# A change to a kernel

A Trainium2 kernel in Tile. Each change is traced through the code before it is run; then its result is given, and at the end why.

## The inputs

From the reference program:

~~~python
D_MODEL = 1024
BATCH = 1
SEQ = 128
DEPTH = 2
DEC_BATCH = 1
DEC_SEQ = 512
PAST_LEN = 128
GRID_W = 64
EPS = 1e-6
GATE_FLOOR = 1e-30
GDN_HEADS = 4
GDN_DK = 64
GDN_DV = 64
GDN_CONV = 5
GDN_CHUNK = 64
GDN_QK = GDN_HEADS * GDN_DK
GDN_W = GDN_HEADS * GDN_DV
GDN_CONV_CH = 2 * GDN_QK + GDN_W
HG_HEADS = 4
HG_DK = 64
HG_DV = 64
HG_CHUNK = 64
HG_QK = HG_HEADS * HG_DK
HG_W = HG_HEADS * HG_DV
MLA_HEADS = 4
MLA_Q_RANK = 384
MLA_KV_RANK = 256
MLA_NOPE = 128
MLA_ROPE = 64
MLA_DV = 128
MLA_QK = MLA_NOPE + MLA_ROPE
MLA_W = MLA_HEADS * MLA_DV
ROPE_BASE = 10000.0
Q_BLOCK = 128
MIX_W = GDN_W + HG_W + MLA_W
IN_SIZES = (GDN_QK, GDN_QK, GDN_W, GDN_W, 2 * GDN_HEADS, 2 * GDN_HEADS,
            HG_QK, HG_W, 2 * HG_QK, HG_W,
            MLA_Q_RANK, MLA_KV_RANK, MLA_ROPE)
IN_DIM = sum(IN_SIZES)
D_FF = -(-8 * D_MODEL // (3 * 256)) * 256
kernel_name = 'hybrid_gdn_hgrn2_mla_diffusion_step'
F32 = jnp.float32
~~~

The reference program's inputs, by name, type and shape:

~~~text
x_prompt: float32 [1, 128, 1024]
x_sample: float32 [1, 512, 1024]
cache_mla_ckv: float32 [1, 2, 128, 256]
cache_mla_krope: float32 [1, 2, 128, 64]
state_gdn: float32 [1, 2, 2, 4, 64, 64]
state_hgrn: float32 [1, 2, 2, 4, 64, 64]
c: float32 [1, 1024]
c_ctx: float32 [1024]
w_ada: float32 [2, 1024, 6144]
b_ada: float32 [2, 6144]
g_pre_mix: float32 [2, 1024]
g_post_mix: float32 [2, 1024]
g_pre_ffn: float32 [2, 1024]
g_post_ffn: float32 [2, 1024]
w_in: float32 [2, 1024, 3024]
w_out: float32 [2, 1024, 1024]
gdn_conv_w: float32 [2, 768, 5]
gdn_a_log: float32 [2, 2, 4]
gdn_dt_bias: float32 [2, 2, 4]
gdn_norm_w: float32 [2, 64]
hgrn_lb: float32 [2, 256]
hgrn_norm_w: float32 [2, 64]
mla_q_norm_w: float32 [2, 384]
mla_w_uq: float32 [2, 384, 768]
mla_kv_norm_w: float32 [2, 256]
mla_w_ukv: float32 [2, 256, 1024]
w_ffn_in: float32 [2, 1024, 5632]
w_ffn_out: float32 [2, 2816, 1024]
~~~

## The kernel

This version passes the check below. Parts that the changes do not touch are left out, as marked.

~~~python
import math
from contextlib import ExitStack
import numpy as np
import concourse.bass as bass
import concourse.tile as tile
from concourse import mybir
F32 = mybir.dt.float32
F32R = mybir.dt.float32r
U32 = mybir.dt.uint32
AF = mybir.ActivationFunctionType
ALU = mybir.AluOpType
AX = mybir.AxisListType
L = 2
D = 1024
KD = 8
TS, TP, TC = 512, 128, 128
NT = TS + TP
HALF = NT // 2
NC = NT // 64
NCS = TS // 64
NFF = 22
EPS = 1e-6
FLOOR = 1e-30
HALVES = ((0, HALF), (HALF, NT), (HALF, TS), (TS, NT))
SEGS = (((0, HALF, 0),), ((HALF, TS, 0), (TS, NT, 1)), ((HALF, TS, 0),), ((TS, NT, 1),))
BASE = (0, HALF, HALF, HALF)
WHOLE = tuple(enumerate(HALVES[:2]))
def local(piece):
    a, b = HALVES[piece]
    return slice(a - BASE[piece], b - BASE[piece])
QSCALE = 192 ** -0.5
HP = (slice(0, 64), slice(64, 128))
BUFS = {"h": 8, "r": 12, "w0": 7, "w1": 7}
NRAW = 7
NSPLIT = 3
WK = 4
SCRATCH = 4096
EPRI = 40000
WPRI = 20000
ORDER = "g0 g1 i0|2*e0 i1+L0|2*m0+e1 P0|f0 a0|m1+f1"
ALAG, BLAG = 3, 1
NSP, NFILL, NPACE = 6, 8, 8
AD0, AD1 = 7, 3
UTAGS = ("w1", "w1", "w1", "h", "h", "r", "r", "r")
SPRI = 5000
NKEEP = 6
GR = (1, 2), (1, 2)
MPRI = 8000
HPRI = 0
KPRI = 0
CPRI = 8000
T_Q, T_K, T_V, T_Z = 0, 1, 2, 3
W_AB = 8
FIRST = ((W_AB, ("g0", "g1")), (T_V, ("g0", "g1")))
W_HG = 9
W_CQ = 19
W_CKV = 22
N_WIN = 24
V_GPM, V_GOM, V_GPF, V_GOF, V_BADA = 0, 8, 16, 24, 32
V_CONV, V_GNW, V_HNW, V_QNW, V_KNW = 80, 110, 111, 112, 115
V_ALOG, V_DT = 117, 121
NVEC = 125
C_ID, C_OBD, C_L, C_U, C_GM, C_LU = 0, 128, 256, 512, 640, 1024
C_SEL, C_PERM, C_DUP = 1152, 1168, 1296
NCST = 1552
def shape_constants():
# ... lines 67 to 69 left out
    same = (p[:, None] // 64) == (p[None, :] // 64)
# ... lines 71 to 79 left out
    for n, b in enumerate((2, 4, 8, 16, 32)):
        blk = (r // (2 * b)) == (q // (2 * b))
        lo = blk & ((r // b) % 2 == 1) & ((q // b) % 2 == 0)
        up = blk & ((r // b) % 2 == 0) & ((q // b) % 2 == 1)
        c[:, C_GM + (n + 1) * 64:C_GM + (n + 2) * 64] = lo | up
        if b == 16:
            c[:, C_LU:C_LU + 64] = lo
            c[:, C_LU + 64:C_LU + 128] = up
    for hp in range(2):
# ... lines 89 to 99 left out
def rope_tables():
    rows = TS // 64
    row = np.repeat(np.arange(rows, dtype=np.float32), 64)
    col = np.tile(np.arange(64, dtype=np.float32), rows)
# ... lines 104 to 109 left out
    st = sn[:, f // 32, f % 16].T * np.where((f // 16) % 2 == 0, -1.0, 1.0)[:, None]
# ... lines 111 to 114 left out
def gview(arr, g):
    return arr[:, g, 0:NCS] if g < 2 else arr[:, :, NCS:NC]
def pview(t, g):
    if g < 2:
        return t.rearrange("p (c t) -> p c t", t=64)
    return t[:, 0:256].rearrange("p (d c t) -> p d c t", d=2, t=64)
def flat3(ap):
    return ap.rearrange("p c t -> p (c t)")
def all_mask(m):
    return m.unsqueeze(2).to_broadcast([128, 2, NC, 64])
def all_scal(s):
    return s.unsqueeze(3).to_broadcast([128, 2, NC, 64])
def units(g):
    if g < 2:
        return [(g, c, c * 64) for c in range(NCS)]
    return [(d, NCS + c, (d * 2 + c) * 64) for d in range(2) for c in range(NC - NCS)]
def two(ap, i0, i1):
    st = i1 - i0
    if st > 0:
        return ap[:, i0:i1 + 1:st]
    return ap[:, i0:(i1 - 1 if i1 > 0 else None):st]
class Builder:
    def __init__(self, ctx, tc, I, O, dbg=None):
        self.tc, self.nc, self.I, self.O = tc, tc.nc, I, O
        self.dbg = dbg
        mk = lambda n, **k: ctx.enter_context(tc.tile_pool(name=n, bufs=1, **k))
# ... lines 141 to 150 left out
    def nm(self, s):
        self.uid += 1
        return f"{s}_{self.uid}"
    def blk(self, shape, dt=F32, tag=None):
        tag = tag or self.btag
        return self.rp.tile(list(shape), dt, tag=tag, name=self.nm(tag), bufs=BUFS[tag])
    def use(self, ptag, btag):
        self.ptag, self.btag = ptag, btag
    def small(self, tag, shape, bufs=1, dt=F32):
        return self.sp.tile(shape, dt, tag=tag, name=self.nm(tag), bufs=bufs)
    def ps(self, shape=(128, 512), tag=None):
        tag = tag or self.ptag
        if tag == "g":
            self.alt = 1 - getattr(self, "alt", 0)
            tag = f"g{self.alt}"
        return self.pp.tile(list(shape), F32, tag=tag, name=self.nm("m"), bufs=2)
    def tap(self, name, ap):
        if self.dbg is not None:
            self.dbg(self.nc, name, ap)
    def setup(self):
        nc, I = self.nc, self.I
        nc.scalar.preload_act_table_set("natural_log_exp_and_others")
        ct = self.small("ct", [128, KD, 2])
        nc.sync.dma_start(out=ct, in_=I["cT"])
        self.cst = self.cp.tile([128, NCST], F32, name="cst")
        nc.sync.dma_start(out=self.cst[:, 0:C_OBD], in_=I["cst"][:, 0:C_OBD])
        self.vec = self.cp.tile([128, L, NVEC], F32, name="vec")
        nc.sync.dma_start(out=self.vec, in_=I["vecs"])
        c = self.cst
        self.ident = c[:, C_ID:C_ID + 128]
        self.obd = c[:, C_OBD:C_OBD + 128]
        self.Lm = c[:, C_L:C_L + 256].rearrange("p (d j) -> p d j", d=2)
        self.U = c[:, C_U:C_U + 128].rearrange("p (d j) -> p d j", d=2)
        self.GM = c[:, C_GM:C_GM + 384].rearrange("p (b j) -> p b j", b=6)
        self.lo16, self.up16 = c[:, C_LU:C_LU + 64], c[:, C_LU + 64:C_LU + 128]
        self.sel = c[:, C_SEL:C_SEL + 16].rearrange("p (h j) -> p h j", h=2)
        self.perm = c[:, C_PERM:C_PERM + 128]
        self.dup = c[:, C_DUP:C_DUP + 256].rearrange("p (r j) -> p r j", r=2)
        self.onesD = self.cp.tile([128, 128], F32, name="onesD")
        nc.vector.memset(self.onesD, 1.0 / D)
        self.epst = self.cp.tile([128, 1], F32, name="epst")
        nc.vector.memset(self.epst, EPS)
        self.onet = self.cp.tile([128, 1], F32, name="onet")
        nc.vector.memset(self.onet, 1.0)
        self.drP = [self.dp.tile([8, 2 * NC, 16, 16], F32, name=f"drP{i}") for i in range(2)]
        self.drT = [self.dp.tile([8, 2 * NC, 16, 16], F32, name=f"drT{i}") for i in range(2)]
        self.xd = [self.dp.tile([128, KD, NT], F32, name=f"xd{i}") for i in range(3)]
        self.mods, self.mod = {}, {}
        e = self.small("ce", [128, KD, 2])
        self.ex(e, ct, AF.Exp, scale=-1.0)
        nc.vector.tensor_scalar_add(e, e, 1.0)
        nc.vector.reciprocal(e, e)
        self.sc = self.cp.tile([128, KD, 32], F32, name="silu_c")
        nc.vector.memset(self.sc, 0.0)
        nc.vector.tensor_tensor(out=self.sc[:, :, 0:2], in0=ct, in1=e, op=ALU.mult)
        lb = self.small("lbe", [128, L, 2])
        nc.sync.dma_start(out=lb, in_=I["lb"])
        mxl = self.small("lbm", [128, 2])
        nc.vector.tensor_tensor(out=mxl, in0=lb[:, 0], in1=lb[:, 1], op=ALU.max)
        for l in range(L):
            nc.vector.tensor_tensor(out=lb[:, l], in0=lb[:, l], in1=mxl, op=ALU.subtract)
        self.ex(lb, lb, AF.Exp)
        sm = self.small("lbs", [128, 2])
        nc.vector.tensor_tensor(out=sm, in0=lb[:, 0], in1=lb[:, 1], op=ALU.add)
        nc.vector.reciprocal(sm, sm)
        self.lb = self.cp.tile([128, L, 2], F32, name="lbounds")
        self.lb1 = self.cp.tile([128, L, 2], F32, name="lbounds1")
        g = self.small("lbg", [128, L, 2])
        for l in range(L):
            nc.vector.tensor_tensor(out=g[:, l], in0=lb[:, l], in1=sm, op=ALU.mult)
        nc.vector.tensor_tensor(out=g[:, 1], in0=g[:, 0], in1=g[:, 1], op=ALU.add)
        for l in range(L):
            nc.vector.tensor_tensor(out=self.lb[:, l], in0=g[:, l], in1=g[:, 0], op=ALU.subtract)
        nc.vector.tensor_scalar(out=self.lb1, in0=self.lb, scalar1=-1.0, scalar2=1.0, op0=ALU.mult, op1=ALU.add)
    def ada(self, l, groups, tag, btag, depth):
        nc, I = self.nc, self.I
        ring = [self.blk([128, 2, 512], tag=btag) for _ in range(depth)]
        unit = 0
        if l not in self.mods:
            self.mods[l] = self.small("mods", [128, 48, 2], bufs=2)
        mods = self.mods[l]
        for ng in groups:
            acc = self.ps(tag=tag)
            for k in range(KD):
                for j in range(4):
                    raw = ring[unit // 2 % depth][:, unit % 2]
                    unit += 1
                    nc.sync.dma_start(out=raw, in_=I["w_ada"][l, ng, k, j])
                    nc.tensor.matmul(acc[32 * j:32 * j + 32, :], lhsT=self.sc[:, k, :], rhs=raw,
                                     start=(k == 0), stop=(k == KD - 1), tile_position=(0, 32 * j))
                    if j % 2 or k + 1 < KD:
                        yield
            row = ring[unit // 2 % depth][:, unit % 2]
            unit += 1
            nc.scalar.activation(row, acc, AF.Copy)
            tp = self.ps(tag=tag)
            for b in range(4):
                nc.tensor.transpose(tp[:, b * 128:(b + 1) * 128], row[:, b * 128:(b + 1) * 128], self.ident)
            tpv = tp.rearrange("p (b j r) -> p b j r", b=4, j=4)
            for b in range(4):
                mv = mods[:, ng * 16:(ng + 1) * 16].rearrange("p (j b) s -> p j b s", b=4)[:, :, b]
                bv = self.vec[:, l, V_BADA + ng * 16:V_BADA + (ng + 1) * 16].rearrange("p (j b) -> p j b", b=4)[:, :, b]
                nc.vector.tensor_tensor(out=mv, in0=tpv[:, b, :, 0:2],
                                        in1=bv.unsqueeze(2).to_broadcast([128, 4, 2]), op=ALU.add)
            self.ada_end(l, ng)
    def start(self, xs, tag, btag, depth):
        nc, I = self.nc, self.I
# ... lines 258 to 262 left out
        for f in range(2):
# ... lines 264 to 280 left out
            G = self.small("mg", [128, 4, 2], bufs=2)
# ... lines 282 to 286 left out
        cr = self.cp.tile([128, 384], F32R, name="cstr")
# ... lines 288 to 291 left out
    def ada_end(self, l, ng):
        nc = self.nc
        mods = self.mods[l]
        def gv(off):
            return self.vec[:, l, off:off + 8].unsqueeze(2).to_broadcast([128, 8, 2])
        def gain(nme, sc, off):
            t = self.small(nme, [128, 8, 2], bufs=2)
            nc.vector.tensor_scalar_add(t, sc, 1.0)
            nc.vector.tensor_tensor(out=t, in0=t, in1=gv(off), op=ALU.mult)
            return t
        def gate(nme, gt, off):
            t = self.small(nme, [128, 8, 2], bufs=2)
            nc.vector.tensor_tensor(out=t, in0=gt, in1=gv(off), op=ALU.mult)
            return t
# ... lines 306 to 312 left out
        if ng == 2:
            m["G2"] = gain("G2", mods[:, 32:40], V_GPF)
            m["P2"] = gate("P2", mods[:, 40:48], V_GOF)
    def ex(self, dst, src, f, **kw):
        i = self.nc.scalar.activation(dst, src, f, **kw)
        if self.tab is not None:
            self.after(i, self.tab)
        self.exps.append(i)
        return i
    def silu(self, dst, src, wait=True):
        i = self.nc.scalar.activation(dst, src, AF.Silu)
        for e in self.exps if wait else ():
            self.after(i, e)
        self.silus.append(i)
        return i
    def retable(self):
        self.tab = self.nc.scalar.preload_act_table_set("natural_log_exp_and_others")
        for e in self.silus:
            self.after(self.tab, e)
        self.exps, self.silus = [], []
    def after(self, inst, earlier):
        dep = mybir.DependencyInfo(mybir.DependencyClass.NoSync, mybir.DependencyReason.DATA)
        self.tc.add_manual_dep(inst.ins, earlier.ins.name, dep, reason="activation table order")
    def rstd_from(self, dst, src, scale=1.0):
        self.ex(dst, src, AF.Ln, bias=self.epst, scale=scale)
        self.ex(dst, dst, AF.Exp, scale=-0.5)
    def stat(self, btag):
        return self.blk([128, 4, HALF], tag=btag)
    def stat_add(self, st, src, k, sl=slice(0, HALF)):
        nc = self.nc
        t = st[:, 1 + k % 2, sl] if k else st[:, 0, sl]
        nc.scalar.activation(t, src, AF.Square)
        if k:
            nc.vector.tensor_tensor(out=st[:, 0, sl], in0=st[:, 0, sl], in1=t, op=ALU.add)
    def stat_end(self, st, tag, sl=slice(0, HALF)):
        ps = self.ps((128, sl.stop - sl.start), tag)
        self.nc.tensor.matmul(ps, lhsT=self.onesD, rhs=st[:, 0, sl], start=True, stop=True)
        rs = st[:, 3, sl]
        self.rstd_from(rs, ps)
        return rs
    def wide(self, btag, dt=F32):
        ts = [self.blk([128, 4, HALF], dt, btag) for _ in range(2)]
        return lambda k: ts[k // 4][:, k % 4]
    def x_load(self, src, half, btag):
        a, b = HALVES[half]
        ts = [self.blk([128, 4, HALF], tag=btag) for _ in range(2)]
        for g in range(2):
            self.nc.sync.dma_start(out=ts[g], in_=src[:, 4 * g:4 * g + 4, a:b])
        return ts, (lambda k: ts[k // 4][:, k % 4])
    def x_store(self, dst, half, ts):
        a, b = HALVES[half]
        for g in range(2):
            self.nc.sync.dma_start(out=dst[:, 4 * g:4 * g + 4, a:b], in_=ts[g])
    def unit(self, x, half, tag, btag):
        st = self.stat(btag)
        for k in range(KD):
            self.stat_add(st, x(k), k)
        rs = self.stat_end(st, tag)
        for k in range(KD):
            self.nc.vector.tensor_tensor(out=x(k), in0=x(k), in1=rs, op=ALU.mult)
    def modulate(self, x, h, G, sh, half, k0):
        nc = self.nc
        h0 = HALVES[half][0]
        for i in range(4):
            xk, hk, lk = x(k0 + i), h[0](k0 + i), h[1](k0 + i)
            for (a, b, s) in SEGS[half]:
                v, hi = xk[:, a - h0:b - h0], hk[:, a - h0:b - h0]
                nc.scalar.activation(hi, v, AF.Identity, bias=sh[:, i, s:s + 1], scale=G[:, i, s:s + 1])
                nc.vector.tensor_scalar(out=v, in0=v, scalar1=G[:, i, s:s + 1], scalar2=sh[:, i, s:s + 1], op0=ALU.mult, op1=ALU.add)
            nc.vector.tensor_tensor(out=lk, in0=xk, in1=hk.bitcast(F32), op=ALU.subtract)
    def norm_mod(self, x, st, G, sh, half, tag):
        nc = self.nc
        rs = self.stat_end(st, tag)
        hi_, lo_ = self.wide("h", F32R), self.wide("h", F32R)
        h0 = HALVES[half][0]
        for k in range(KD):
            u = self.small("u", [128, HALF], bufs=2)
            for (a, b, s) in SEGS[half]:
                a, b = a - h0, b - h0
                nc.vector.scalar_tensor_tensor(out=u[:, a:b], in0=x(k)[:, a:b], scalar=G[:, k, s:s + 1],
                                               in1=rs[:, a:b], op0=ALU.mult, op1=ALU.mult)
            for (a, b, s) in SEGS[half]:
                a, b = a - h0, b - h0
                hi, lo = hi_(k)[:, a:b], lo_(k)[:, a:b]
                nc.scalar.activation(hi, u[:, a:b], AF.Identity, bias=sh[:, k, s:s + 1])
                nc.vector.scalar_tensor_tensor(out=lo, in0=u[:, a:b], scalar=sh[:, k, s:s + 1],
                                               in1=hi.bitcast(F32), op0=ALU.add, op1=ALU.subtract)
        return hi_, lo_
    def norm_quads(self, ts, st, G, sh, half, tag, own):
        nc = self.nc
        rs = self.stat_end(st, tag)
        h0 = HALVES[half][0]
        parts = []
        for g in range(2):
            for i in range(4):
                k = 4 * g + i
                for (a, b, s) in SEGS[half]:
                    v = ts[g][:, i, a - h0:b - h0]
                    nc.vector.scalar_tensor_tensor(out=v, in0=v, scalar=G[:, k, s:s + 1], in1=rs[:, a - h0:b - h0],
                                                   op0=ALU.mult, op1=ALU.mult)
                    nc.scalar.activation(v, v, AF.Identity, bias=sh[:, k, s:s + 1])
            parts.append(self.quad(ts[g], "h"))
        return parts
    def quad(self, src, btag):
        hi, lo = self.blk([128, 4, HALF], F32R, btag), self.blk([128, 4, HALF], F32R, btag)
        self.split(hi, lo, src)
        return hi, lo
    def combine(self, t0, t1, tags):
        nc = self.nc
        (a11, a12), (a21, a22) = t0, t1
        op = lambda o, a, b, f=ALU.subtract: nc.vector.tensor_tensor(out=o, in0=a, in1=b, op=f)
        op(a22, a21, a22)
        n1 = self.quad(a22, tags[0])
        op(a21, a11, a21)
        op(a11, a22, a11)
        n2 = self.quad(a11, tags[1])
        n3 = self.quad(a21, tags[2])
        op(a12, a12, a11, ALU.add)
        return n1, n2, n3, self.quad(a12, tags[3])
    def seven(self, l, n, A, u, prev, tmp):
        nc = self.nc
        W = self.I["w_ffi"]
        A11, A12, A22, n1, n2, n3, s4 = A
        with self.tc.high_priority(offset=WPRI):
            raw = []
            for j, g in ((0, 0), (1, 0), (1, 1), (0, 1)):
                r = self.wp.tile([128, WK * 128], F32, tag="raw", name=self.nm("raw"), bufs=NRAW)
                nc.sync.dma_start(out=r.rearrange("p (k n) -> p k n", n=128), in_=W[l, 2 * n + j][:, 4 * g:4 * g + 4])
                raw.append(r)
        b0, b1, b2, b3 = raw
        def operand(r):
            wh = self.wp.tile([128, WK, 128], F32R, tag="wh", name=self.nm("wh"), bufs=NSPLIT)
            wl = self.wp.tile([128, WK, 128], F32R, tag="wl", name=self.nm("wl"), bufs=NSPLIT)
            self.split(wh, wl, r.rearrange("p (k n) -> p k n", n=128))
            return wh, wl
        def add(o, a, b):
            nc.vector.tensor_tensor(out=o, in0=a, in1=b, op=ALU.add)
        def product(ps, a, w, first):
            i = 0
            for e, f in ((0, 0), (0, 1), (1, 0)):
                for k in range(4):
                    nc.tensor.matmul(ps, lhsT=w[e][:, k], rhs=a[f][:, k], start=first and i == 0, stop=i == 11,
                                     skip_group_check=not first)
                    i += 1
        ps = lambda t: self.pp.tile([128, HALF], F32, tag=t, name=self.nm("g"), bufs=2)
        first = lambda: self.tc.high_priority(offset=EPRI)
        weight = lambda: self.tc.high_priority(offset=WPRI)
        X, Z, Wp = ps("g0"), ps("g1"), ps("c1")
# ... lines 461 to 463 left out
        with first():
            nc.scalar.activation(tmp[:, 0], X, AF.Copy)
        with weight():
            add(b0, b0, b1)
            t1 = operand(b0)
        product(Z, n1, t1, True)
        with first():
            nc.scalar.activation(tmp[:, 2], Z, AF.Copy)
        if prev is not None:
            prev()
        with weight():
            add(b0, b0, b2)
            t2 = operand(b0)
        product(X, n2, t2, False)
        with first():
            nc.scalar.activation(tmp[:, 1], X, AF.Copy)
        with weight():
            w21 = operand(b3)
        product(Wp, A12, w21, True)
        with first():
            nc.vector.tensor_tensor(out=tmp[:, 0], in0=tmp[:, 0], in1=Wp, op=ALU.add)
        self.silu(tmp[:, 0], tmp[:, 0], False)
        with weight():
            w22 = operand(b2)
            add(b1, b1, b2)
        product(Z, s4, w22, False)
        with first():
            nc.vector.tensor_tensor(out=tmp[:, 1], in0=Z, in1=tmp[:, 1], op=ALU.subtract)
        nc.vector.tensor_tensor(out=u[:, 0:HALF], in0=tmp[:, 0], in1=tmp[:, 1], op=ALU.mult)
        with weight():
            t3 = operand(b1)
            add(b0, b0, b3)
        product(X, n3, t3, False)
        with first():
            nc.vector.tensor_tensor(out=tmp[:, 2], in0=tmp[:, 2], in1=X, op=ALU.subtract)
        def last():
            with weight():
                t4 = operand(b0)
            product(X, A22, t4, False)
            self.silu(tmp[:, 3], X, False)
            nc.vector.tensor_tensor(out=u[:, HALF:NT], in0=tmp[:, 3], in1=tmp[:, 2], op=ALU.mult)
        return last
    def post_norm(self, x, y, st, P, piece, tag, nxt=None):
        nc = self.nc
        sl = local(piece)
        rs = self.stat_end(st, tag, sl)
        for k in range(KD):
            for (a, b, s) in SEGS[piece]:
                v = y(k)[:, a - BASE[piece]:b - BASE[piece]]
                nc.vector.scalar_tensor_tensor(out=v, in0=v, scalar=P[:, k, s:s + 1], in1=st[:, 3, a - BASE[piece]:b - BASE[piece]],
                                               op0=ALU.mult, op1=ALU.mult)
            nc.vector.tensor_tensor(out=x(k)[:, sl], in0=x(k)[:, sl], in1=y(k)[:, sl], op=ALU.add)
            if nxt is not None:
                self.stat_add(nxt, x(k), k)
    def split(self, hi, lo, src):
        self.nc.scalar.activation(hi, src, AF.Copy)
        self.nc.vector.tensor_tensor(out=lo, in0=src, in1=hi.bitcast(F32), op=ALU.subtract)
    def weights(self, dram, nk, keep=None, again=False):
        nc = self.nc
        with self.tc.high_priority(offset=WPRI):
            raw = self.wp.tile([128, WK * 128], F32, tag="raw", name=self.nm("raw"), bufs=NRAW)
            wh = self.wp.tile([128, WK, 128], F32R, tag="wh", name=self.nm("wh"), bufs=NSPLIT)
            wl = keep if keep is not None else self.wp.tile([128, WK, 128], F32R, tag="wl", name=self.nm("wl"), bufs=NSPLIT)
            r3 = raw.rearrange("p (k n) -> p k n", n=128)
            nc.sync.dma_start(out=r3[:, :nk], in_=dram)
            if again:
                nc.scalar.activation(wh[:, :nk], r3[:, :nk], AF.Copy)
            else:
                self.split(wh[:, :nk], wl[:, :nk], r3[:, :nk])
        return wh, wl
    def gemm_acc(self, ps, dram, rhs, nk, k0, keep=None, again=False):
        n = min(WK, nk - k0)
        wh, wl = self.weights(dram[:, k0:k0 + n], n, None if keep is None else keep[:, k0:k0 + n], again)
        for k in range(n):
            kk = k0 + k
            for i, (w, e) in enumerate(((wh, 0), (wh, 1), (wl, 0))):
                for h in ps:
                    self.nc.tensor.matmul(ps[h], lhsT=w[:, k], rhs=rhs(e, kk, h),
                                          start=(kk == 0 and i == 0), stop=(kk == nk - 1 and i == 2))
    def gemm_ps(self, halves, tags=("g0", "g1")):
        return {h: self.pp.tile([128, HALVES[h][1] - HALVES[h][0]], F32, tag=tags[h % 2], name=self.nm("g"), bufs=2) for h in halves}
    def gemm(self, dram, rhs, nk, halves=(0, 1), keep=None, again=False):
        ps = self.gemm_ps(halves)
        for k0 in range(0, nk, WK):
            self.gemm_acc(ps, dram, rhs, nk, k0, keep, again)
        return ps
    def out(self, ps, dst):
        for h, p in ps.items():
            a, b = HALVES[h]
            self.nc.scalar.activation(dst[:, a:b], p, AF.Copy)
    def log_sigmoid(self, dst, src, t):
        nc = self.nc
        nc.scalar.activation(t, src, AF.Abs)
        self.ex(t, t, AF.Exp, scale=-1.0)
        self.ex(t, t, AF.Ln, bias=self.onet)
        nc.vector.scalar_tensor_tensor(out=dst, in0=src, scalar=0.0, in1=t, op0=ALU.min, op1=ALU.subtract)
    def gates(self, l, ps):
        nc = self.nc
        mkab = self.mkab
        for h, (a, b) in WHOLE:
            nc.scalar.activation(mkab[0:80, a:b], ps[h][0:80], AF.Copy)
        ab = self.ps((128, NC, 8))
        for c in range(NC):
# ... lines 567 to 570 left out
        def bc(ap):
            return ap.unsqueeze(2).to_broadcast([128, 4, NC])
        xa = self.small("ga_x", [128, 2, 4, NC])
        nc.vector.tensor_tensor(out=xa[:, 0], in0=abv[:, 0], in1=bc(self.vec[:, l, V_DT:V_DT + 4]), op=ALU.add)
        nc.vector.tensor_scalar_mul(xa[:, 1], abv[:, 1], -1.0)
        t = self.small("ga_t", [128, 2, 4, NC])
        nc.scalar.activation(t, xa, AF.Abs)
        self.ex(t, t, AF.Exp, scale=-1.0)
        self.ex(t, t, AF.Ln, bias=self.onet)
        nc.vector.scalar_tensor_tensor(out=t, in0=xa, scalar=0.0, in1=t, op0=ALU.max, op1=ALU.add)
        beta = self.small("beta", [128, 4, NC])
        self.ex(beta, t[:, 1], AF.Exp, scale=-1.0)
        na = self.small("ga_n", [128, 4])
        self.ex(na, self.vec[:, l, V_ALOG:V_ALOG + 4], AF.Exp)
# ... lines 585 to 608 left out
    def conv(self, l, ps, j, cb, acc):
        nc = self.nc
        for a in (0, TS + 2, NT + 4):
            nc.gpsimd.memset(cb[:, a:a + 2], 0.0)
        nc.scalar.activation(cb[:, 2:2 + HALF], ps[0], AF.Copy)
        nc.scalar.activation(cb[:, 2 + HALF:2 + TS], ps[1][:, 0:TS - HALF], AF.Copy)
        nc.scalar.activation(cb[:, 4 + TS:4 + NT], ps[1][:, TS - HALF:HALF], AF.Copy)
        w = lambda i: self.vec[:, l, V_CONV + j * 5 + i:V_CONV + j * 5 + i + 1]
        nc.vector.tensor_scalar_mul(acc, cb[:, 0:NT + 2], w(0))
        for i in range(1, 5):
            nc.vector.scalar_tensor_tensor(out=acc, in0=cb[:, i:i + NT + 2], scalar=w(i), in1=acc, op0=ALU.mult, op1=ALU.add)
# ... lines 620 to 679 left out
    def gdn_main(self, l, pr, KQ, VT):
# ... lines 681 to 684 left out
        E = self.blk([128, 2, NC, 64])
        EG = self.blk([128, 2, NC, 64])
# ... lines 687 to 706 left out
        P = self.blk([128, 2, NC, 64])
# ... lines 708 to 728 left out
        LN, W = lanes[:80, 0], lanes[:80, 1]
        lanes2 = self.blk([128, 2, 2, 16, 16])
        A = lanes2[:80, 0]
# ... lines 732 to 734 left out
        X = self.blk([128, 2, NC, 64])
# ... lines 736 to 753 left out
        K_, V = KQ[:, 1], VT[:, 0].rearrange("p (c t) -> p c t", t=64)
        self.token_major([lambda i: KQ[:, 0, 2 * i:2 * i + 2].rearrange("p c t -> p (c t)"), lambda i: VT[:, 0, i * 128:i * 128 + 128]], [K_, V])
        QD = EG
        PZ = self.blk([128, 2, NC, 64])
# ... lines 758 to 761 left out
        Y = self.blk([128, 2, NC, 64])
        nc.vector.transpose(flat(Y), flat(X))
        TR = self.blk([128, 2, NC, 64])
# ... lines 765 to 782 left out
        R = self.blk([128, 2, NC, 64])
# ... lines 784 to 804 left out
        SH = self.blk([128, 2, NC, 64])
        VN = self.blk([128, 2, NC, 64])
# ... lines 807 to 809 left out
        bt = btail.rearrange("p d c -> p (d c)")
# ... lines 811 to 866 left out
        w0 = W_HG + pr * 5
# ... lines 868 to 873 left out
        ps = inp(w0 + 4, halves)
        for half in halves:
# ... lines 876 to 879 left out
    def hgrn_main(self, l, pr, qv, f):
        nc = self.nc
        Q, VT = qv[:, 0], qv[:, 1]
        lb, lb1 = self.lb[:, l, pr:pr + 1], self.lb1[:, l, pr:pr + 1]
        grp = ((0, NCS), (NCS, NC))
        QP = self.blk([128, 2, NT])
        KS = self.blk([128, 2, NT])
        nc.scalar.activation(QP, f, AF.Abs)
        self.ex(QP, QP, AF.Exp, scale=-1.0)
        self.ex(QP, QP, AF.Ln, bias=self.onet)
        nc.vector.scalar_tensor_tensor(out=KS, in0=f, scalar=0.0, in1=QP, op0=ALU.max, op1=ALU.add)
        nc.vector.scalar_tensor_tensor(out=f, in0=f, scalar=0.0, in1=QP, op0=ALU.min, op1=ALU.subtract)
        self.ex(KS, KS, AF.Exp, scale=-1.0)
        self.ex(f, f, AF.Exp)
        nc.scalar.activation(KS, KS, AF.Copy, scale=lb1)
        nc.scalar.activation(f, f, AF.Identity, scale=lb1, bias=lb)
        nc.vector.tensor_scalar_max(f, f, FLOOR)
        AV = self.blk([128, 2, NC, 64])
        att, VK = AV[:, 0], AV[:, 1]
        KT = self.blk([128, 2, NC, 64])
        self.token_major([lambda i: VT[:, i * 128:i * 128 + 128]], [VK])
        def halves_of(t, c, h, b):
            v = t[h, 0, c * 64:c * 64 + 64]
            return bass.AP(v.tensor, v.offset, [[v.ap[0][0], 64], [2 * b, 32 // b], [NT + b, 2], [1, b]])
# ... lines 904 to 932 left out
        for bi in range(6):
            b = 1 << bi
            KM = pair[:, 1 - bi % 2]
# ... lines 936 to 940 left out
            T = prod[b]
# ... lines 942 to 951 left out
        SH = self.blk([128, 2, NC, 64])
# ... lines 953 to 989 left out
    def rms_tiles(self, l, raw, off, ss):
        nc = self.nc
        n = len(raw)
        for a, b in HALVES[:2]:
            ps = self.ps((128, HALF), "g")
            nc.tensor.matmul(ps, lhsT=self.onesD, rhs=ss[:, a:b], start=True, stop=True)
            rs = ss[:, a:b]
            self.rstd_from(rs, ps, scale=float(D) / (n * 128))
            for k in range(n):
                nc.vector.scalar_tensor_tensor(out=raw[k][:, a:b], in0=raw[k][:, a:b], scalar=self.vec[:, l, off + k:off + k + 1],
                                               in1=rs, op0=ALU.mult, op1=ALU.mult)
    def mla_raw(self, l, ml, inp, sums):
        nc = self.nc
        for raw, w0, off, ss in ((ml[0], W_CKV, V_KNW, sums[:, 0]), (ml[1], W_CQ, V_QNW, sums[:, 1])):
# ... lines 1004 to 1017 left out
    def mla_proj(self, l, ckv, cq):
        nc = self.nc
        I = self.I
# ... lines 1021 to 1054 left out
        V = [self.blk([128, 2, 512], tag="r") for j in range(3)]
# ... lines 1056 to 1069 left out
        for h in range(4):
            wh, wl = self.weights(I["w_uk"][l, h], 2)
            ps = [self.pp.tile([128, n], F32, tag=f"g{j}", name=self.nm("g"), bufs=2) for j, n in enumerate((TS, TC + TP))]
# ... lines 1073 to 1084 left out
        for kt in range(6):
            ps = self.pp.tile([128, 512], F32, tag=f"g{kt % 2}", name=self.nm("g"), bufs=2)
# ... lines 1087 to 1106 left out
        lo = self.blk([128, 2, NT], F32R, "r")
# ... lines 1108 to 1121 left out
    def attention(self, l, state, mix, heads):
# ... lines 1123 to 1126 left out
        def scores(i, h, qt):
# ... lines 1128 to 1130 left out
            P = ring["P"][:, i % 2]
# ... lines 1132 to 1160 left out
        def spread(i, h, qt, P):
            if i % 2 == 0:
                ring["T"] = self.blk([128, 2, NT], tag="h")
            PT = ring["T"][:, i % 2]
# ... lines 1165 to 1202 left out
    def silu_mul(self, fs, pa, pb):
        nc = self.nc
        for h in pa:
            a, b = HALVES[h]
            u = self.small("su", [128, HALF], bufs=2)
            self.silu(u, pa[h], False)
            nc.vector.tensor_tensor(out=u, in0=u, in1=pb[h], op=ALU.mult)
            self.split(fs[:, 0, a:b], fs[:, 1, a:b], u)
    def chain(self, job, steps):
        pace, names = job.split("*") if "*" in job else ("1", job)
        def run():
            for x in names.split("+"):
                g = steps[x[0]](int(x[1]))
                if g is not None:
                    yield from g
        return int(pace), run()
    def together(self, jobs):
        runs = [[n, g, (self.ptag, self.btag)] for n, g in jobs]
        while runs:
            for r in list(runs):
                self.use(*r[2])
                for _ in range(r[0]):
                    if next(r[1], runs) is runs:
                        runs.remove(r)
                        break
                r[2] = (self.ptag, self.btag)
    def layer(self, l, h):
        nc, I = self.nc, self.I
# ... lines 1231 to 1233 left out
        if l == 0:
            for n, tags in FIRST:
                pre[n] = self.gemm_ps((0, 1), tags)
            for k0 in range(0, KD, WK):
                for n in pre:
                    self.gemm_acc(pre[n], I["w_in"][l, n], hv, KD, k0)
        inp = lambda n, halves=(0, 1): pre.pop(n) if n in pre else self.gemm(I["w_in"][l, n], hv, KD, halves)
        filler = self.ada(l, GR[l], "c1", "w1", AD0)
        fill = lambda n: [next(filler, None) for _ in range(n)]
        rb = lambda shape: self.blk(shape, tag="r")
# ... lines 1244 to 1246 left out
        if l > 0:
            hg[0] = rb([128, 2, NT])
            hs[0] = (rb([128, 2, NT]), rb([128, 2, NT]), hg[0][:, 0])
            for _ in self.hgrn_raw(l, 0, inp, hs[0], (0,)):
                pass
        self.use("c0", "w0")
        self.gates(l, inp(W_AB))
        terms, gd, mix, st, mb = [None] * 4, [None] * 2, [None] * 8, [None, None], []
        def gdn(pr):
            self.use(f"c{pr}", f"w{pr}")
            gd[pr] = (rb([128, 2, NC, 64]), rb([128, 2, NT]))
            self.gdn_raw(l, pr, inp, *gd[pr])
            if pr == 0:
                fill(100)
            terms[pr] = self.gdn_main(l, pr, *gd[pr])
        def gdn_end(pr):
            self.use(f"c{pr}", f"w{pr}")
            KQ, VT = gd[pr]
            yield from self.mix_out(VT[:, 0], terms[pr])
            mix[pr] = self.finish_mixer(VT[:, 0], VT[:, 1], self.vec[:, l, V_GNW:V_GNW + 1], f"w{pr}")
        def mla_in():
            r = mb or [rb([128, 2, NT]) for _ in range(2)]
            st[0] = [r[0][:, 0], r[0][:, 1]], [r[1][:, 0], r[1][:, 1], r2[:, 0]]
            yield from self.mla_raw(l, st[0], inp, rb([128, 2, NT]))
        def mla():
            self.use("g", "h")
            st[1] = yield from self.mla_proj(l, *st[0])
        def hgrn_in(pr):
            if hs[pr] is None:
                if hg[0] is None:
                    hg[0] = rb([128, 2, NT])
                hs[pr] = (rb([128, 2, NT]), rb([128, 2, NT]), hg[0][:, pr])
                if not mb:
                    mb.extend(rb([128, 2, NT]) for _ in range(2))
                yield from self.hgrn_raw(l, pr, inp, hs[pr], (0, 1))
            else:
                yield from self.hgrn_raw(l, pr, inp, hs[pr], (1,))
        def hgrn(pr):
            self.use(f"c{pr}", f"w{pr}")
            terms[2 + pr] = yield from self.hgrn_main(l, pr, hs[pr][0], hs[pr][1])
        def hgrn_end(pr):
            self.use(f"c{pr}", f"w{pr}")
            yield from self.mix_out(hs[pr][0][:, 0], terms[2 + pr])
            mix[2 + pr] = self.finish_mixer(hs[pr][0][:, 0], hs[pr][2], self.vec[:, l, V_HNW:V_HNW + 1], f"w{pr}")
        steps = {"g": gdn, "e": gdn_end, "i": hgrn_in, "m": hgrn, "f": hgrn_end, "L": lambda n: mla_in(), "P": lambda n: mla(),
                 "a": lambda n: self.attention(l, st[1], mix, range(4))}
        for group in ORDER.split():
            self.together([self.chain(job, steps) for job in group.split("|")])
        mr = lambda e, k, s: mix[k][:, e, HALVES[s][0]:HALVES[s][1]]
        h2, xs = [None, None], [None, None]
        keep = [self.blk([128, KD, 128], F32R, "h") for _ in range(NKEEP)]
        xin = I["xT"] if l == 0 else self.xd[2 * l - 1]
        for s in range(2):
            tag, bt = f"c{s}", ("w1", "r")[s]
            y = self.wide(bt)
            sy = self.stat(bt)
            for n in range(KD):
                ps = self.gemm(I["w_out"][l, n], mr, KD, (s,), keep[n] if n < NKEEP else None, s > 0 and n < NKEEP)
                nc.scalar.activation(y(n), ps[s], AF.Copy)
                self.stat_add(sy, y(n), n)
            ts, x = self.x_load(xin, s, bt)
            sx = self.stat(bt)
            self.post_norm(x, y, sy, m["P1"], s, tag, sx)
            self.x_store(self.xd[2 * l], s, ts)
            xs[s] = ts
            h2[s] = self.norm_quads(ts, sx, m["G2"], m["sh2"], s, tag, bt)
        fs = [self.blk([128, 2, NT], F32R, "w0") for n in range(NSP)]
        ffi = lambda n, halves: self.gemm(I["w_ffi"][l, n], lambda e, k, s: h2[s][k // 4][e][:, k % 4], KD, halves)
        filler = self.ada(l + 1, tuple(g for g in range(3) if g not in GR[l + 1]), "c0", "r", AD1) if l + 1 < L else iter(())
        for halves in ((0,), (1,)):
            for n in range(NSP):
                pa = ffi(2 * n, halves)
                pb = ffi(2 * n + 1, halves)
                with self.tc.high_priority(offset=SPRI if 0 in halves else 0):
                    self.silu_mul(fs[n], pa, pb)
                if n == 0 and 1 in halves:
                    combos = self.combine(xs[0], xs[1], ("w1", "r", "w1", "r"))
        A = (h2[0][0], h2[0][1], h2[1][1]) + combos
        last, us = None, []
        for i, n in enumerate(range(NSP, NFF)):
            if i % 2 == 0:
                pair = self.blk([128, 2, NT], tag=UTAGS[i // 2])
            us.append(pair[:, i % 2])
            last = self.seven(l, n, A, us[-1], last, rb([128, 4, HALF]))
            if n >= NFILL:
                fill(NPACE)
        last()
        fill(100)
        self.retable()
        for u, tag in zip(us, ["w0"] * (7 - NSP) + ["r"] * 4 + ["w1"] * 7 + ["r"] * 4):
            fs.append(self.blk([128, 2, NT], F32R, tag))
            self.split(fs[-1][:, 0], fs[-1][:, 1], u)
        ys = [self.wide("r") for s in range(2)]
        sy = [self.stat(("h", "w0")[s]) for s in range(2)]
        ffo = lambda n, halves: self.gemm(I["w_ffo"][l, n], lambda e, k, s: fs[k][:, e, HALVES[s][0]:HALVES[s][1]], NFF, halves)
        nl = self.mod.get(l + 1)
        hn, xs = [None, None], {}
        for pieces, ns in (((0, 1), range(4)),) + tuple(((q,), range(4, KD)) for q in (0, 1)):
            for n in ns:
                ps = ffo(n, pieces)
                for q in pieces:
                    s, sl = min(q, 1), local(q)
                    nc.scalar.activation(ys[s](n)[:, sl], ps[q], AF.Copy)
                    self.stat_add(sy[s], ys[s](n)[:, sl], n, sl)
            if len(pieces) == 2:
                continue
            q = pieces[0]
            s = min(q, 1)
            tag, bt = f"c{s}", ("h", "w0")[s]
            if s not in xs:
                xs[s] = self.x_load(self.xd[2 * l], s, bt)
            ts, x = xs[s]
            if nl is None:
                self.post_norm(x, ys[s], sy[s], m["P2"], q, tag)
                a, b = HALVES[q]
                for g in range(2):
                    nc.sync.dma_start(out=self.O["yT"][:, 4 * g:4 * g + 4, a:b], in_=ts[g][:, :, local(q)])
            else:
                sx = self.stat(bt)
                self.post_norm(x, ys[s], sy[s], m["P2"], q, tag, sx)
                self.x_store(self.xd[2 * l + 1], s, ts)
                hn[s] = self.norm_mod(x, sx, nl["G1"], nl["sh1"], s, tag)
        return hn
    def run(self):
        self.setup()
        xs = [self.x_load(self.I["xT"], s, "r")[1] for s in range(2)]
        for s in range(2):
            self.unit(xs[s], s, f"c{s}", "w1")
        h = self.start(xs, "c0", "w0", 7)
        for l in range(L):
            h = self.layer(l, h)
def body(tc, I, O, dbg=None):
    with ExitStack() as ctx:
        Builder(ctx, tc, I, O, dbg).run()
def layout(inp):
    f = {k: np.asarray(v) for k, v in inp.items()}
    a = {}
    x = np.concatenate([f["x_sample"][0], f["x_prompt"][0]], axis=0)
    a["xT"] = x.T.reshape(KD, 128, NT).transpose(1, 0, 2)
    cc = np.stack([f["c"][0], f["c_ctx"]], axis=1)
    a["cT"] = cc.reshape(KD, 128, 2).transpose(1, 0, 2)
    a["w_ada"] = f["w_ada"].reshape(L, KD, 128, 3, 4, 512).transpose(0, 3, 1, 4, 2, 5)
    def vec(n, cols):
        return f[n].reshape(L, cols, 128).transpose(2, 0, 1)
    def dup(v):
        return np.concatenate([v, v], axis=1).T[:, :, None]
    cw = f["gdn_conv_w"].reshape(L, 6, 128, 5).transpose(2, 0, 1, 3).reshape(128, L, 30)
    def perhead(v):
        o = v.reshape(L, 2, 2, 2).transpose(3, 0, 2, 1).reshape(2, L, 4)
        return np.repeat(o, 64, axis=0)
# ... lines 1397 to 1404 left out
    o = 0
    for n, s in (("gq", 256), ("gk", 256), ("gv", 256), ("gz", 256), ("ga", 8), ("gb", 8), ("hq", 256), ("hi", 256),
                 ("hf", 512), ("hg", 256), ("cq", 384), ("ckv", 256), ("kr", 64)):
        off[n] = (o, s)
        o += s
    def take(n, i0, n_):
        return w[:, :, off[n][0] + i0:off[n][0] + i0 + n_]
# ... lines 1412 to 1416 left out
    for pr in range(2):
        cols += [take("hq", pr * 128, 128), take("hf", pr * 128, 128), take("hf", 256 + pr * 128, 128),
                 take("hi", pr * 128, 128), take("hg", pr * 128, 128)]
    cols += [take("cq", k * 128, 128) for k in range(3)] + [take("ckv", k * 128, 128) for k in range(2)]
    def tiles(m):
        l, k, n = m.shape
        return m.reshape(l, k // 128, 128, n // 128, 128).transpose(0, 3, 2, 1, 4)
# ... lines 1424 to 1436 left out
    def st(v):
        return v[0].reshape(L, 2, 2, 2, 64, 64).transpose(0, 3, 4, 1, 2, 5).reshape(L, 128, 2, 2, 64)
# ... lines 1439 to 1443 left out
_OUTS = {"yT": (128, KD, NT), "ckv": (L, 128, 2, TP), "kr": (L, 64, TP), "gst": (L, 128, 2, 2, 64), "hst": (L, 128, 2, 2, 64)}
def results(r):
    y = np.asarray(r["yT"]).transpose(2, 1, 0).reshape(NT, D)
    ckv = np.asarray(r["ckv"]).transpose(0, 3, 2, 1).reshape(1, L, TP, 256)
    kr = np.asarray(r["kr"]).transpose(0, 2, 1)[None]
    def st(v):
        return np.ascontiguousarray(np.asarray(v).reshape(L, 2, 64, 2, 2, 64).transpose(0, 3, 4, 1, 2, 5).reshape(1, L, 2, 4, 64, 64))
    return (np.ascontiguousarray(y[None, TS:]), np.ascontiguousarray(y[None, :TS]), np.ascontiguousarray(ckv),
            np.ascontiguousarray(kr), st(r["gst"]), st(r["hst"]))
def kernel(**inputs):
# ... lines 1454 to 1456 left out
    arrays, I, O = {}, {}, {}
    for name, a in layout(inputs).items():
        arrays[f"in_{name}_dram"] = a
        I[name] = nc.dram_tensor(f"in_{name}_dram", a.shape, mybir.dt.from_np(a.dtype), kind="ExternalInput").ap()
    for name, shape in _OUTS.items():
        O[name] = nc.dram_tensor(f"out_{name}_dram", shape, F32, kind="ExternalOutput").ap()
# ... lines 1463 to 1467 left out
~~~

## The check

Each version is built for the chip and then run in the instruction-level simulator with its race detector on. The run must end, and the outputs must be finite and agree with the reference within bounds. A version can fail by a data race, a semaphore race, a deadlock, NaN or inf, wrong values, a read of memory that it has not written, or a refusal by the build. The simulator fills memory that was never written with NaN and refuses most reads of bytes that still belong to an earlier tile. Tile gives a tile its slot at its first write; tiles of one tag take their slots in the order in which the code first writes them, while other ready work may be reordered; a deadlock over slots is found when the kernel is built.

## Change 1, to the kernel above

~~~diff
--- before.py
+++ after.py
@@ -39,9 +39,9 @@
 WPRI = 20000
 ORDER = "g0 g1 i0|2*e0 i1+L0|2*m0+e1 P0|f0 a0|m1+f1"
 ALAG, BLAG = 3, 1
-NSP, NFILL, NPACE = 6, 8, 8
+NSP, NFILL, NPACE = 5, 7, 8
 AD0, AD1 = 7, 3
-UTAGS = ("w1", "w1", "w1", "h", "h", "r", "r", "r")
+UTAGS = ("w1", "w1", "w1", "h", "h", "r", "r", "r", "w0")
 SPRI = 5000
 NKEEP = 6
 GR = (1, 2), (1, 2)
@@ -380,37 +380,20 @@
                 nc.scalar.activation(hi, v, AF.Identity, bias=sh[:, i, s:s + 1], scale=G[:, i, s:s + 1])
                 nc.vector.tensor_scalar(out=v, in0=v, scalar1=G[:, i, s:s + 1], scalar2=sh[:, i, s:s + 1], op0=ALU.mult, op1=ALU.add)
             nc.vector.tensor_tensor(out=lk, in0=xk, in1=hk.bitcast(F32), op=ALU.subtract)
-    def norm_mod(self, x, st, G, sh, half, tag):
-        nc = self.nc
-        rs = self.stat_end(st, tag)
-        hi_, lo_ = self.wide("h", F32R), self.wide("h", F32R)
-        h0 = HALVES[half][0]
-        for k in range(KD):
-            u = self.small("u", [128, HALF], bufs=2)
-            for (a, b, s) in SEGS[half]:
-                a, b = a - h0, b - h0
-                nc.vector.scalar_tensor_tensor(out=u[:, a:b], in0=x(k)[:, a:b], scalar=G[:, k, s:s + 1],
-                                               in1=rs[:, a:b], op0=ALU.mult, op1=ALU.mult)
-            for (a, b, s) in SEGS[half]:
-                a, b = a - h0, b - h0
-                hi, lo = hi_(k)[:, a:b], lo_(k)[:, a:b]
-                nc.scalar.activation(hi, u[:, a:b], AF.Identity, bias=sh[:, k, s:s + 1])
-                nc.vector.scalar_tensor_tensor(out=lo, in0=u[:, a:b], scalar=sh[:, k, s:s + 1],
-                                               in1=hi.bitcast(F32), op0=ALU.add, op1=ALU.subtract)
-        return hi_, lo_
-    def norm_quads(self, ts, st, G, sh, half, tag, own):
+    def norm_quads(self, xs, ts, st, G, sh, half, tag):
         nc = self.nc
         rs = self.stat_end(st, tag)
         h0 = HALVES[half][0]
         parts = []
         for g in range(2):
+            for i in (0, 2):
+                nc.vector.tensor_tensor(out=ts[g][:, i:i + 2], in0=xs[g][:, i:i + 2],
+                                        in1=rs.unsqueeze(1).to_broadcast([128, 2, HALF]), op=ALU.mult)
             for i in range(4):
                 k = 4 * g + i
                 for (a, b, s) in SEGS[half]:
                     v = ts[g][:, i, a - h0:b - h0]
-                    nc.vector.scalar_tensor_tensor(out=v, in0=v, scalar=G[:, k, s:s + 1], in1=rs[:, a - h0:b - h0],
-                                                   op0=ALU.mult, op1=ALU.mult)
-                    nc.scalar.activation(v, v, AF.Identity, bias=sh[:, k, s:s + 1])
+                    nc.scalar.activation(v, v, AF.Identity, bias=sh[:, k, s:s + 1], scale=G[:, k, s:s + 1])
             parts.append(self.quad(ts[g], "h"))
         return parts
     def quad(self, src, btag):
@@ -503,18 +486,23 @@
             self.silu(tmp[:, 3], X, False)
             nc.vector.tensor_tensor(out=u[:, HALF:NT], in0=tmp[:, 3], in1=tmp[:, 2], op=ALU.mult)
         return last
-    def post_norm(self, x, y, st, P, piece, tag, nxt=None):
-        nc = self.nc
-        sl = local(piece)
-        rs = self.stat_end(st, tag, sl)
-        for k in range(KD):
-            for (a, b, s) in SEGS[piece]:
-                v = y(k)[:, a - BASE[piece]:b - BASE[piece]]
-                nc.vector.scalar_tensor_tensor(out=v, in0=v, scalar=P[:, k, s:s + 1], in1=st[:, 3, a - BASE[piece]:b - BASE[piece]],
-                                               op0=ALU.mult, op1=ALU.mult)
-            nc.vector.tensor_tensor(out=x(k)[:, sl], in0=x(k)[:, sl], in1=y(k)[:, sl], op=ALU.add)
+    def scaled(self, y, st, ps, P, n, half):
+        for (a, b, s) in SEGS[half]:
+            a, b = a - BASE[half], b - BASE[half]
+            self.nc.scalar.activation(y[:, a:b], ps[:, a:b], AF.Copy, scale=P[:, n, s:s + 1])
+        self.stat_add(st, ps, n)
+    def post_norm(self, xs, ys, st, tag, nxt=None, out=None):
+        nc = self.nc
+        rs = self.stat_end(st, tag)
+        for k in range(0, KD, 2):
+            x, y = (t[k // 4][:, k % 4:k % 4 + 2] for t in (xs, ys))
+            nc.vector.tensor_tensor(out=y, in0=y, in1=rs.unsqueeze(1).to_broadcast([128, 2, HALF]), op=ALU.mult)
+            nc.vector.tensor_tensor(out=x, in0=x, in1=y, op=ALU.add)
             if nxt is not None:
-                self.stat_add(nxt, x(k), k)
+                for i in range(2):
+                    self.stat_add(nxt, x[:, i], k + i)
+            if out is not None:
+                nc.sync.dma_start(out=out[:, k:k + 2], in_=x)
     def split(self, hi, lo, src):
         self.nc.scalar.activation(hi, src, AF.Copy)
         self.nc.vector.tensor_tensor(out=lo, in0=src, in1=hi.bitcast(F32), op=ALU.subtract)
@@ -1298,18 +1286,17 @@
         xin = I["xT"] if l == 0 else self.xd[2 * l - 1]
         for s in range(2):
             tag, bt = f"c{s}", ("w1", "r")[s]
-            y = self.wide(bt)
+            y = [self.blk([128, 4, HALF], tag=bt) for _ in range(2)]
             sy = self.stat(bt)
             for n in range(KD):
                 ps = self.gemm(I["w_out"][l, n], mr, KD, (s,), keep[n] if n < NKEEP else None, s > 0 and n < NKEEP)
-                nc.scalar.activation(y(n), ps[s], AF.Copy)
-                self.stat_add(sy, y(n), n)
+                self.scaled(y[n // 4][:, n % 4], sy, ps[s], m["P1"], n, s)
             ts, x = self.x_load(xin, s, bt)
             sx = self.stat(bt)
-            self.post_norm(x, y, sy, m["P1"], s, tag, sx)
+            self.post_norm(ts, y, sy, tag, sx)
             self.x_store(self.xd[2 * l], s, ts)
-            xs[s] = ts
-            h2[s] = self.norm_quads(ts, sx, m["G2"], m["sh2"], s, tag, bt)
+            xs[s] = y
+            h2[s] = self.norm_quads(ts, y, sx, m["G2"], m["sh2"], s, tag)
         fs = [self.blk([128, 2, NT], F32R, "w0") for n in range(NSP)]
         ffi = lambda n, halves: self.gemm(I["w_ffi"][l, n], lambda e, k, s: h2[s][k // 4][e][:, k % 4], KD, halves)
         filler = self.ada(l + 1, tuple(g for g in range(3) if g not in GR[l + 1]), "c0", "r", AD1) if l + 1 < L else iter(())
@@ -1333,39 +1320,33 @@
         last()
         fill(100)
         self.retable()
-        for u, tag in zip(us, ["w0"] * (7 - NSP) + ["r"] * 4 + ["w1"] * 7 + ["r"] * 4):
+        for u, tag in zip(us, ["w0"] + ["r"] * 4 + ["w1"] * 7 + ["r"] * 4 + ["w0"] * (6 - NSP)):
             fs.append(self.blk([128, 2, NT], F32R, tag))
             self.split(fs[-1][:, 0], fs[-1][:, 1], u)
-        ys = [self.wide("r") for s in range(2)]
-        sy = [self.stat(("h", "w0")[s]) for s in range(2)]
+        ys = [[self.blk([128, 4, HALF], tag="r") for _ in range(2)] for s in range(2)]
+        sy = [self.stat("h") for s in range(2)]
         ffo = lambda n, halves: self.gemm(I["w_ffo"][l, n], lambda e, k, s: fs[k][:, e, HALVES[s][0]:HALVES[s][1]], NFF, halves)
         nl = self.mod.get(l + 1)
-        hn, xs = [None, None], {}
+        hn = [None, None]
         for pieces, ns in (((0, 1), range(4)),) + tuple(((q,), range(4, KD)) for q in (0, 1)):
             for n in ns:
                 ps = ffo(n, pieces)
-                for q in pieces:
-                    s, sl = min(q, 1), local(q)
-                    nc.scalar.activation(ys[s](n)[:, sl], ps[q], AF.Copy)
-                    self.stat_add(sy[s], ys[s](n)[:, sl], n, sl)
+                for s in pieces:
+                    self.scaled(ys[s][n // 4][:, n % 4], sy[s], ps[s], m["P2"], n, s)
             if len(pieces) == 2:
                 continue
-            q = pieces[0]
-            s = min(q, 1)
+            s = pieces[0]
             tag, bt = f"c{s}", ("h", "w0")[s]
-            if s not in xs:
-                xs[s] = self.x_load(self.xd[2 * l], s, bt)
-            ts, x = xs[s]
+            ts, x = self.x_load(self.xd[2 * l], s, bt)
             if nl is None:
-                self.post_norm(x, ys[s], sy[s], m["P2"], q, tag)
-                a, b = HALVES[q]
-                for g in range(2):
-                    nc.sync.dma_start(out=self.O["yT"][:, 4 * g:4 * g + 4, a:b], in_=ts[g][:, :, local(q)])
+                a, b = HALVES[s]
+                self.post_norm(ts, ys[s], sy[s], tag, out=self.O["yT"][:, :, a:b])
             else:
                 sx = self.stat(bt)
-                self.post_norm(x, ys[s], sy[s], m["P2"], q, tag, sx)
+                self.post_norm(ts, ys[s], sy[s], tag, sx)
                 self.x_store(self.xd[2 * l + 1], s, ts)
-                hn[s] = self.norm_mod(x, sx, nl["G1"], nl["sh1"], s, tag)
+                p = self.norm_quads(ts, ys[s], sx, nl["G1"], nl["sh1"], s, tag)
+                hn[s] = [lambda k, e=e, p=p: p[k // 4][e][:, k % 4] for e in range(2)]
         return hn
     def run(self):
         self.setup()
~~~

### Trace

1. The diff, in order.
- Constants: `NSP` 6→5, `NFILL` 8→7, and `UTAGS` gains a ninth entry, `"w0"`.
- `norm_mod` is removed. `norm_quads` now reads `xs`, writes `ts`, multiplies by a broadcast `rs`, and applies G and sh in one activation.
- `scaled` is new: ACT reads PSUM with `scale=P[...]` into y, then `stat_add` reads the same PSUM.
- `post_norm` works on two blocks at a time and may store pairs to `yT`.
- Output projection: y is two raw tiles, `xs[s] = y`, and `norm_quads(ts, y, ...)` is called.
- The tag list for the late splits is now `["w0"] + ["r"]*4 + ["w1"]*7 + ["r"]*4 + ["w0"]*(6-NSP)`.
- Last GEMM: both `sy` tiles take tag h, the pieces are whole halves, and `hn` becomes lists of lambdas over quads.

2. Counts. `range(NSP, NFF)` is 5..21, so there are 17 units. `i // 2` runs 0..8, giving 9 pairs, and `UTAGS` has 9 entries. The tag list has 1+4+7+4+1 = 17 entries, and 5+17 = 22 `fs` tiles equals `NFF`. No index fails and `zip` drops nothing. `NFILL` 7 starts the filler at i = 2, as before.

3. `scaled`. Is a per-partition scale legal with `AF.Copy`? `hgrn_main` has `nc.scalar.activation(KS, KS, AF.Copy, scale=lb1)`, the same form, and ScalarE may read PSUM. Half 1 has segments (320,512,0) and (512,640,1); less BASE 320 they become 0:192 and 192:320, inside a 320-column ps. The statistic is taken from the unscaled ps, as the norm needs; y holds P·y and later gets `rs`. The old form computed y·P·rs, so the algebra matches.

4. `post_norm`. `t[k // 4][:, k % 4:k % 4 + 2]` gives, for k = 0, tile 0 blocks 0:2; for k = 4, tile 1 blocks 0:2; for k = 6, tile 1 blocks 2:4. `rs` is `st[:, 3]`, 320 wide, written by `rstd_from`. `stat_add(nxt, x[:, i], k + i)` starts with k = 0, which writes `st[:, 0]` directly. The output slice is `[:, k:k+2]` of an 8-block view. All match.

5. `norm_quads`. Does it read stale bytes? For g = 0 it writes `ts[0]` (the y tile) blocks 0:2 and 2:4 from `xs[0]` and `rs`, then applies `G*v + sh` to each block. y was last read by `post_norm`, and Tile orders that overwrite. The x tile stays intact for `x_store`. `combine` receives `xs[0], xs[1]`, now the y tiles, which hold the modulated values that the old `ts` held. `hn[s]` indexes `p[k // 4][e][:, k % 4]` with e and p bound as defaults, so late binding does no harm. The head of `layer` that forms `hv` is left out.

6. Later xs[0] 2, n1 2, n3 2 and a first pair make 7; once `combine` ends, xs[0] leaves room for the other pairs: 4+3 = 7. Tag h: `h2` holds 8. `A` omits `h2[1][0]`, whose two slots free after the plain phase and serve the two h pairs. Both fit.

7. Tag h at the layer's end: sy0, sy1, ts 2, sx 1, quads 4 = 9 against 8. Does the ninth block? `sy[0]` has its last read in `post_norm` for s = 0, before the quads, so its slot returns; `ts` and `sx` follow. At s = 1 the s = 0 quads hold 4 and `sy[1]` ends before the next four. This closes.

8. Tag w0 around the late splits. `BUFS` gives `"w0": 7` and the diff leaves it alone. First writes in code order:
- `fs[0..4]`: 5 tiles, written by `silu_mul`, read by every `ffo` product.
- i = 16 (n = 21): `pair = self.blk([128, 2, NT], tag=UTAGS[8])`, tag w0, sixth tile. It holds `us[16]` alone, written by `last()`.
- split of `us[0]` with tag w0: `fs[5]`, seventh tile.
- `us[1..4]`→r, `us[5..11]`→w1, `us[12..15]`→r.
- `us[16]`→w0: `fs[21]`, eighth tile.
The older w0 tiles, mixer outputs among them, can all have gone and the sum is still eight.

9. Can one of the seven leave before `fs[21]` is first written? The pair's readers are in `self.split(fs[-1][:, 0], fs[-1][:, 1], u)` for `us[16]`. Its first instruction, `activation(hi, src, AF.Copy)`, reads the pair and writes `fs[21]`. So the pair is released only after an instruction that itself needs the slot.

10. Could an `fs` tile leave instead? Each of `fs[0..5]` is read by `ffo(n, ...)` for n up to 7 in both halves. Every product stops only at kk = 21, which reads `fs[21]`. Sixteen half-products would have to be open to finish with `fs[0]`, but `gemm_ps` has tags g0 and g1 with `bufs=2`, four tiles. A later `ffo` needs a ps released by `scaled`, which needs a finished product. That way is closed as well, and reordering cannot help, since it is all dependence.

11. Does the same count hit the passing code? There w0 had `fs[0..5]` plus one split, 7, with no u pair on w0. Its eighth tile was `sy[1]`. There the `ps` was drained by `activation(ys...)` and the statistic read ys, so the products could finish and free `fs` while `sy[1]` waited. That eighth tile sat off the path; `fs[21]` sits on it.

12. Tag r, briefly: `fs` 4+4 and `ys` 4 = 12, as before. Pairs 5..7 hold `us[10..15]`. Before the last four splits, r holds 4 fs and 3 pairs, so there is room.

13. Weighing: arithmetic, shapes and operands of the new norm code follow through. The fault met is the w0 demand: eight tiles for seven slots, where the eighth is written from the sixth and no other holder can end without the eighth. It holds on every schedule and in layer 0 already. The forecast is a deadlock over slots, found when the kernel is built.

Verdict before the run: it deadlocks (chance of passing: 3 in 100).

### Result

The version deadlocked.

~~~text
DeadlockException: Deadlock detected!
Tile w1_1814_11892 (needed by I-11900, InstDMACopy from kernel.py::238) is waiting for a slot of tag 'w1' of pool 'region' (bufs=7); all of that tag's slots are held by w1_1444_9531, w1_1445_9534, w1_1446_9537, w1_1447_9540, w1_1448_9543, w1_1449_9546, w1_1450_9549.
Tile w0_1455_9564 (needed by I-9565, InstActivation from kernel.py::507) is waiting for a slot of tag 'w0' of pool 'region' (bufs=7); all of that tag's slots are held by w0_1414_9358, w0_1439_9516, w0_886_6263, w0_887_6264, w0_888_6265, w0_889_6266, w0_890_6267.
Tile wh_1508_9958 (needed by I-9961, InstActivation from kernel.py::507) is waiting for a slot of tag 'wh' of pool 'weights' (bufs=3); all of that tag's slots are held by wh_1480_9726, wh_1500_9901, wh_1505_9928.
Tile g_1502_9925 (needed by I-9933, InstMatmult from kernel.py::529) is waiting for a slot of tag 'g0' of pool 'psum' (bufs=2); all of that tag's slots are held by g_1462_9573, g_1482_9748.
Tile g_1503_9926 (needed by I-9934, InstMatmult from kernel.py::529) is waiting for a slot of tag 'g1' of pool 'psum' (bufs=2); all of that tag's slots are held by g_1463_9574, g_1483_9749.
Tile raw_1530_10164 (needed by I-10167, InstDMACopy from kernel.py::516) is waiting for a slot of tag 'raw' of pool 'weights' (bufs=7); all of that tag's slots are held by raw_1507_9957, raw_1510_9987, raw_1513_10017, raw_1516_10047, raw_1519_10077, raw_1524_10104, raw_1527_10134.
If the tiles on a line above must be live at the same time, raise bufs= for their tag or give some of them another tag.
  line 1444, in kernel: with tile.TileContext(nc) as tc:
~~~

## Trying a fix

Steps 8 to 10 found it: w0_1455_9564 is `fs[21]`; w0_886 to w0_890 are `fs[0..4]`, w0_1439 `fs[5]`, w0_1414 the pair of `us[16]`. The w1, wh, g and raw lines follow. `fs[21]` needs an independent slot; tag h has one once the products end.

~~~diff
--- before.py
+++ after.py
@@ -1321,5 +1321,5 @@
         fill(100)
         self.retable()
-        for u, tag in zip(us, ["w0"] + ["r"] * 4 + ["w1"] * 7 + ["r"] * 4 + ["w0"] * (6 - NSP)):
+        for u, tag in zip(us, ["w0"] + ["r"] * 4 + ["w1"] * 7 + ["r"] * 4 + ["h"] * (6 - NSP)):
             fs.append(self.blk([128, 2, NT], F32R, tag))
             self.split(fs[-1][:, 0], fs[-1][:, 1], u)
~~~

Splitting `us[16]` then waits only for `last()`, and w0 peaks at seven. Tag h carries `fs[21]`, two `sy`, two `ts`, `sx` and the first quad: exactly eight. The second quad reuses the slots of `sy[0]` and `ts`, whose readers precede it. At s = 1 the products have ended, so `fs[21]` is gone. The tile size is the same. The remaining risk is a second fault at the layer boundary, which the build never reached. Chance of passing: 85 in 100.

The patched version passed the check.

The run confirms that the build orders the program and that the values stay within bounds; the patched version was not run on a chip. The patch cures the fault and keeps the change, but `fs[21]` holds an h slot during the `ffo` products. Putting `us[0]` in h instead also counts to seven. "which the build never reached" is too strong: `w1_1814` is a ring tile of layer 1's `ada`, already traced; only ordering stopped earlier.

## Why change 1 failed

The deciding rule is one slot per live tile, given by the code's `BUFS` and by the message: a write needs a slot that some tile can leave without that write. Before the change no `u` pair used w0, and the tag list put `fs[21]` in r, so the eighth w0 tile, `sy[1]`, was off the path of the products.

On a chip. The build stops while the instructions are being ordered, so no program exists and nothing reaches a chip.

The trace in hindsight. Steps 8 to 10 decided it. Step 8 has one false detail: `us[16]` "written by `last()`". The body of `seven` writes `u[:, 0:HALF]`, and `last()` writes only `u[:, HALF:NT]`; the count stands. The forecast before the patched run says "waits only for `last()`" and passes over the same write. The other recounts hold: 17 units, 9 pairs, 17 late tags, 22 `fs` tiles, 16 half-products against four PSUM tiles.

Step 11 rightly names what protected the earlier kernel, though it does not quote the old tag list. The patched version keeps the norm code and `UTAGS` as the change wrote them, so its pass bears out steps 3 to 6 for the simulator. It also bears out the reuse of slots in step 7, there with `fs[21]` as one more tile in h.

To carry over. For each tag, list the holders at each first write in code order. If the tag is full, check that some holder can end without the waiting write. A source read by that very write cannot give up its slot first, and neither can a tile whose last reader depends on that write.
